# A change to a kernel

A Trainium2 kernel in Tile. Each change is traced through the code before it is run; then its result is given, and at the end why.

## The inputs

From the reference program:

~~~python
D_MODEL = 1024
BATCH = 1
SEQ = 256
DEPTH = 1
MIX_WIDTH = D_MODEL
CONV_WIDTH = MIX_WIDTH // 2
FFT_WIDTH = MIX_WIDTH - CONV_WIDTH
GROUP_DIM = 64
CONV_HEADS = CONV_WIDTH // GROUP_DIM
FFT_GROUPS = FFT_WIDTH // GROUP_DIM
IN_PROJ_WIDTH = 3 * CONV_WIDTH + FFT_WIDTH
CONV_K = 3
MEM_LEN = 256
XATTN_HEADS = 4
XATTN_HEAD_DIM = D_MODEL // XATTN_HEADS
N_EXPERTS = 32
TOP_K = 4
D_EXPERT = D_MODEL
SWIGLU_LIMIT = 7.0
SWIGLU_ALPHA = 1.702
ROW_BLOCK = 128
EPS = 1e-5
DEPTH_2 = 4
N_MIXERS = 3
ROPE_THETA = 500000.0
EPS_2 = 1e-6
Q_BLOCK = 128
MASK_VALUE = -1e30
A_HEADS = 8
A_HEAD_DIM = D_MODEL // A_HEADS // 2
A_V_DIM = 2 * A_HEAD_DIM
A_ROT = A_HEAD_DIM // 4
B_HEADS = 16
B_Q_RANK = 384
B_KV_RANK = 256
B_NOPE = 64
B_ROPE = 32
B_V = 64
C_GROUPS = ((128, 1), (512, 4), (2048, 16))
C_HEADS = 16
C_HEAD_DIM = 64
C_ROT = C_HEAD_DIM // 4
C_BLOCK = 64
FFN_DIM = -(-8 * D_MODEL // (3 * 256)) * 256
N_A = (DEPTH_2 + 2) // 3
N_B = (DEPTH_2 + 1) // 3
N_C = DEPTH_2 // 3
def setup_inputs(seed=0):
    out = dict(first_inputs(seed))
    for name, value in second_inputs(seed + 1).items():
        if name != "x":
            out[name + "_2"] = value
    return out
def setup_inputs(seed=0):
    import zlib
    import numpy as np
    out = dict(_drawn_inputs(seed))
    spreads = {}
    factors = {'norm_xattn': 8.0,
     'b_gate_up': 3.304,
     'b_down': 2.682,
     'final_norm_2': 2.829,
     'a_lambda_q2_2': 3.265,
     'a_subln_2': 3.262,
     'b_q_norm_2': 8.0,
     'b_kv_norm_2': 8.0}
    for name, (base, spread) in spreads.items():
        noise = np.random.default_rng([zlib.crc32(name.encode()), seed]).standard_normal(out[name].shape)
        drawn = base * np.exp(spread * noise) if base else spread * noise
        out[name] = jnp.asarray(drawn.astype(out[name].dtype))
    for name, factor in factors.items():
        out[name] = (out[name] * factor).astype(out[name].dtype)
    return out
~~~

## The kernel

This version passes the check below. Parts that the changes do not touch are left out, as marked.

~~~python
import math
from contextlib import ExitStack
import numpy as np
import concourse.bass as bass
import concourse.tile as tile
from concourse import mybir
F32 = mybir.dt.float32
F32R = mybir.dt.float32r
BF16 = mybir.dt.bfloat16
I32 = mybir.dt.int32
AF = mybir.ActivationFunctionType
OP = mybir.AluOpType
AX = mybir.AxisListType
PSUM = bass.MemoryType.PSUM
D = 1024
S = 256
P = 128
KT = D // P
EPS1 = 1e-5
# ... lines 20 to 26 left out
class Norm:
    def __init__(self, k, rows, g, eps, hh, hl, scale=None):
        self.k, self.rows, self.g, self.eps, self.hh, self.hl, self.scale = k, rows, g, eps, hh, hl, scale
        self.s4 = k.small.tile([P, 2, 2], F32, tag="ss4", name=k.nm("ss4"))
        self.xg = {}
    def add(self, half, acc=None):
        k, nc = self.k, self.k.nc
        sl = slice(half * 512, (half + 1) * 512)
        for t in range(2):
            x = self.rows[t][:, sl]
            if acc is not None:
                if self.scale is None:
                    nc.vector.tensor_tensor(x, acc[t][half], x, op=OP.add)
                else:
                    nc.vector.scalar_tensor_tensor(x, acc[t][half], self.scale[:, t:t + 1], x, op0=OP.mult, op1=OP.add)
            self.xg[half, t] = k.nw.tile([P, 512], F32, tag="xg", name=k.nm("xg"))
            nc.vector.tensor_tensor(self.xg[half, t], x, self.g[:, sl], op=OP.mult)
    def turn(self, half):
        k, nc = self.k, self.k.nc
        ks = slice(half * 4, half * 4 + 4)
        for t in range(2):
            ts = slice(t * P, (t + 1) * P)
            tp = k.bank(k.nm("tp"))
            for j in range(4):
                nc.tensor.transpose(tp[:, j * P:(j + 1) * P], self.xg[half, t][:, j * P:(j + 1) * P], k.ident)
            v = tp.rearrange("p (a b) -> p a b", a=4)
            if self.hl is None:
                nc.scalar.activation(self.hh[half][:, :, ts], v, AF.Copy)
            else:
                k.evac_split(v, self.hh[:, ks, ts], self.hl[:, ks, ts])
        for t in range(2):
            k.squares(self.rows[t][:, half * 512:(half + 1) * 512], self.s4[:, half, t:t + 1])
    def done(self):
        k = self.k
        ss = k.small.tile([P, 2], F32, tag="ss2", name=k.nm("ss2"))
        k.nc.vector.tensor_tensor(ss, self.s4[:, 0, :], self.s4[:, 1, :], op=OP.add)
        return self.hh, self.hl, k.rstd(ss, D, self.eps, w=2)
    def alone(self):
        for half in range(2):
            self.add(half)
            self.turn(half)
        return self.done()
class RawNorm(Norm):
# ... lines 70 to 74 left out
class LastNorm(Norm):
    def add(self, half, acc=None):
# ... lines 77 to 95 left out
class Kernel:
    def __init__(self, tc, A, taps=None):
        self.tc = tc
        self.nc = tc.nc
        self.A = A
# ... lines 101 to 112 left out
    def setup(self, ctx):
        nc, tc, A = self.nc, self.tc, self.A
        self.const = ctx.enter_context(tc.tile_pool(name="const", bufs=1, reuse_waits="tile"))
        self.small = ctx.enter_context(tc.tile_pool(name="small", bufs=4, reuse_waits="tile"))
        self.nw = ctx.enter_context(tc.tile_pool(name="nw", bufs=2, reuse_waits="tile"))
# ... lines 118 to 122 left out
        self.X = [self.const.tile([P, D], F32, name=f"x{t}") for t in range(2)]
# ... lines 124 to 129 left out
    def load(self, *names, cuts=1, inner=RAW, ordered=False):
        tiles = []
# ... lines 132 to 138 left out
        for c in range(cuts):
            for t, src in tiles:
                n = min(inner, src.shape[-1])
                cs = slice(n * c // cuts, n * (c + 1) // cuts)
                to, fr = (v.rearrange("p (k n) -> p k n", n=n)[:, :, cs] for v in (t[:, :src.shape[-1]], src))
                dma = self.nc.sync.dma_start(to, fr)
                if ordered:
                    self.tc.keep_in_program_order(dma)
# ... lines 147 to 153 left out
    def run_ahead(self, *names, ordered=False):
        for n in names:
            self.ahead.append((n, self.load(n, ordered=ordered)[0]))
# ... lines 157 to 182 left out
    def gain(self, ap, n=D, pool=None, tag="gain"):
        t = (pool or self.nw).tile([P, n], F32, tag=tag, bufs=1, name=self.nm("gain"))
        self.nc.sync.dma_start(t, ap.partition_broadcast(P))
        return t
# ... lines 187 to 196 left out
    def norm_T(self, gain_ap, eps, scale=None):
        hh, hl = self.hT_tiles()
        return Norm(self, self.X, self.gain(gain_ap), eps, hh, hl, scale)
# ... lines 200 to 209 left out
    def hT_tiles(self):
        self.both = self.htp.tile([P, KT, 2, S], F32R, tag="hhl", name=self.nm("hhl"))
        return self.both[:, :, 0, :], self.both[:, :, 1, :]
    def phase1(self):
        nc, tc, A = self.nc, self.tc, self.A
        with ExitStack() as ctx:
            self.keep = keep = ctx.enter_context(tc.tile_pool(name="keep1", bufs=1, reuse_waits="tile"))
            self.wsp = ctx.enter_context(tc.tile_pool(name="wsp1", bufs=4, reuse_waits="tile"))
            self.htp = ctx.enter_context(tc.tile_pool(name="htp1", bufs=2, reuse_waits="tile"))
            g_mem = self.gain(A["norm_mem"])
            mem = self.load(("mem",), cuts=2)[0]
            rows = [mem[:, t * D:(t + 1) * D] for t in range(2)]
            self.ahead.append((("w_k", 0), self.load(("w_k", 0), cuts=2, inner=512)[0]))
            for t in range(2):
                nc.sync.dma_start(self.X[t], A["x"][t])
            mh, ml = self.hT_tiles()
            r_m = Norm(self, rows, g_mem, EPS1, mh, ml).alone()[2]
            rb = self.spread(r_m)
            kT = keep.tile([P, KT, S], F32, name="kT")
            def ev_k(ps, f, u):
                nc.vector.tensor_tensor(kT[:, u * 4 + f:u * 4 + f + 2, :], ps, rb[:, None, :].to_broadcast([P, 2, S]), op=OP.mult)
            for u in range(2):
                self.proj_B(self.raw(("w_k", u)), mh, ml, lambda ps, f, u=u: ev_k(ps, f, u))
            g_mix = self.gain(A["norm_mix"])
            hh, hl = self.hT_tiles()
            norm = Norm(self, self.X, g_mix, EPS1, hh, hl)
            for half in range(2):
                for t in range(2):
                    self.squares(self.X[t][:, half * 512:(half + 1) * 512], norm.s4[:, half, t:t + 1])
            r = norm.done()[2]
            for half in range(2):
                sl = slice(half * 512, (half + 1) * 512)
                for t in range(2):
                    norm.xg[half, t] = hn = self.nw.tile([P, 512], F32, tag="xg", name=self.nm("hn"))
                    nc.vector.scalar_tensor_tensor(hn, self.X[t][:, sl], r[:, t:t + 1], g_mix[:, sl], op0=OP.mult, op1=OP.mult)
                norm.turn(half)
            with ExitStack() as mctx:
                h = self.mixer(mctx, hh, hl)
            with ExitStack() as mctx:
                return self.xattn(mctx, h, kT, (mh, ml, r_m))
    def flush(self):
        todo, self.later = self.later, []
        for f in todo:
            f()
    def blocks(self, unit, acc, hh, hl, k0, nk, ncol, first, last):
        u3 = unit[:, :nk * ncol].rearrange("p (k n) -> p k n", k=nk)
        step = 2 if ncol > 384 else 1024 // ncol
        def piece(s0, n):
            ns, w = min(step, nk - s0), min(512, ncol - n)
            wh, wl = self.split(u3[:, s0:s0 + ns, n:n + w], (ns, w))
            for s in range(ns):
                k = k0 + s0 + s
                for t in range(2):
                    ts = slice(t * P, (t + 1) * P)
                    self.mm3(acc[t][n // 512][:, :w], hh[:, k, ts], hl[:, k, ts], wh[:, s, :], wl[:, s, :],
                             first and s0 + s == 0, last and s0 + s == nk - 1)
        return [[lambda s0=s0, n=n: piece(s0, n) for s0 in range(0, nk, step)] for n in range(0, ncol, 512)]
    def proj_A(self, *args):
        banks = self.blocks(*args)
        n = sum(map(len, banks))
        for i, fs in enumerate(zip(*banks)):
            for j, f in enumerate(fs):
                f()
                if i * len(banks) + j == min(1, n - 1):
                    self.flush()
    def finish(self, banks, acc, norm):
        first, second = banks
        for f in first:
            f()
        norm.add(0, acc)
        h = (len(second) + 1) // 2
        for f in second[:h]:
            f()
        norm.turn(0)
        for f in second[h:]:
            f()
        norm.add(1, acc)
        norm.turn(1)
        return norm.done()
    def proj_B(self, unit, hh, hl, evac):
        u3 = unit.rearrange("p (k n) -> p k n", k=KT)
        for half in range(2):
            ps = self.bank(self.nm("pb"))
            for f in range(2):
                c = half * 256 + f * P
                wh, wl = self.split(u3[:, :, c:c + P], (KT, P))
                o = ps[:, f * S:(f + 1) * S]
                for k in range(KT):
                    self.mm3(o, wh[:, k, :], wl[:, k, :], hh[:, k, :], hl[:, k, :], k == 0, k == KT - 1)
            evac(ps.rearrange("p (f s) -> p f s", f=2), half * 2)
    def banks(self, nn=2):
        by_n = [[self.bank(self.nm("acc")) for _ in range(2)] for _ in range(nn)]
        return [[b[t] for b in by_n] for t in range(2)]
    def mixer(self, ctx, hh, hl):
        nc, tc, A = self.nc, self.tc, self.A
        X = self.X
# ... lines 306 to 316 left out
        self.proj_A(self.raw(("w_in", 0)), acc, hh, hl, 0, KT, 512, True, True)
# ... lines 318 to 326 left out
        self.proj_B(self.raw(("w_in", 1)), hh, hl, ev_c)
# ... lines 328 to 340 left out
        self.proj_B(self.raw(("w_in", 2)), hh, hl, ev_v)
# ... lines 342 to 372 left out
        self.proj_B(self.raw(("w_in", 3)), hh, hl, ev_b)
# ... lines 374 to 379 left out
        return self.finish(banks, acc, self.norm_T(A["norm_xattn"], EPS1, r_c))
    def feature_rstd(self, sq, n):
# ... lines 382 to 387 left out
        return self.rstd(ps[:, 0:2], n, EPS1, w=2)
    def resid(self, acc, r, ns=(0, 1)):
        nc = self.nc
        for n in ns:
            for t in range(2):
                xs = self.X[t][:, n * 512:(n + 1) * 512]
# ... lines 394 to 397 left out
    def xattn(self, ctx, h, kT, memory):
        nc, tc, A = self.nc, self.tc, self.A
        m = ctx.enter_context(tc.tile_pool(name="xa", bufs=1, reuse_waits="tile"))
        w2 = ctx.enter_context(tc.tile_pool(name="xw", bufs=2, reuse_waits="tile"))
        qT = self.keep.tile([P, KT, S], F32, tag="q", name="qT")
        vt = m.tile([P, 2, D], F32, tag="vt", name="vt")
# ... lines 404 to 410 left out
        nc.sync.dma_start(self.br, A["b_router"].partition_broadcast(P))
        nc.sync.dma_start(self.iota, A["iota"].partition_broadcast(P))
        nc.sync.dma_start(self.tab, A["pick"])
        nc.sync.dma_start(self.tri, A["tri"])
        hh, hl, r = h
        r16 = m.tile([P, 2], F32, name="r16")
        nc.vector.tensor_scalar(r16, r, 1.0 / 16.0, None, op0=OP.mult)
        for u in range(2):
            self.proj_B(self.raw(("w_q", u)), hh, hl,
                        lambda ps, f, u=u: nc.scalar.activation(qT[:, u * 4 + f:u * 4 + f + 2, :], ps, AF.Copy))
        oh, ol = self.hT_tiles()
        pTs = []
        for h in range(4):
            tp = self.bank(self.nm("tpx"))
            ps = self.bank(self.nm("sc"))
            for t in range(2):
                for j in range(2):
                    f = h * 2 + j
                    nc.tensor.matmul(ps[:, t * S:(t + 1) * S], qT[:, f, t * P:(t + 1) * P], kT[:, f, :],
                                     start=j == 0, stop=j == 1)
            mx = self.small.tile([P, 2], F32, tag="mx", name=self.nm("mx"))
            nc.vector.tensor_reduce(mx, ps.rearrange("p (t s) -> p t s", t=2), axis=AX.X, op=OP.max)
# ... lines 433 to 467 left out
        norm = RawNorm(self, self.X, self.gain(A["norm_ffn"]), EPS1, [hT[:, 0:4, :], hT[:, 4:8, :]], None)
# ... lines 469 to 475 left out
        norm.add(0, acc)
        second[0]()
        norm.turn(0)
        second[1]()
        norm.add(1, acc)
        logits(0)
        norm.turn(1)
        logits(1)
        return norm, lps
    def moe(self, after, routed):
        nc, tc, A = self.nc, self.tc, self.A
        X = self.X
        with ExitStack() as ctx:
# ... lines 489 to 492 left out
            w2 = ctx.enter_context(tc.tile_pool(name="moew", bufs=2, reuse_waits="tile"))
            units = [("w_moe", e0 + i, u) for e0 in range(0, 32, 2)
                     for i, u in ((0, 0), (0, 1), (0, 2), (0, 3), (1, 0), (1, 1), (1, 2), (1, 3), (0, 4), (1, 4), (0, 5), (1, 5))]
            self.run_ahead(*units[:7], ordered=True)
            br, iota, tab = self.br, self.iota, self.tab
            braw = w2.tile([P, 2, 512], F32, tag="xt", name="braw")
            self.tc.keep_in_program_order(nc.sync.dma_start(braw, A["b_gu"]))
# ... lines 500 to 502 left out
            self.run_ahead(*units[7:9], ordered=True)
            norm, lps = routed
            hs = m.tile([P, 2, D], F32, name="htok")
            r = norm.done()[2]
            for t in range(2):
                nc.vector.scalar_tensor_tensor(hs[:, t, :], X[t], r[:, t:t + 1], norm.g, op0=OP.mult, op1=OP.mult)
# ... lines 509 to 525 left out
            nc.vector.tensor_reduce(need, gt, axis=AX.X, op=OP.add)
# ... lines 527 to 538 left out
            nc.vector.tensor_reduce(sm, wt, axis=AX.X, op=OP.add)
# ... lines 540 to 566 left out
            def gate_up(e, xt, c0, part=None):
                pg = self.bank(self.nm("pg"))
                pu = self.bank(self.nm("pu"))
                for b, ps in ((0, pg), (1, pu)):
                    def add_bias():
                        at, v = slice(e // 4 % 4 * 32, e // 4 % 4 * 32 + 32), e % 4 * 2 + b
# ... lines 573 to 583 left out
                    if b == 0:
                        gs = self.nw.tile([P, 512], F32, tag="junk", bufs=1, name=self.nm("gs"))
                        nc.vector.tensor_scalar(gs, pg, 7.0, None, op0=OP.min)
                        sg = self.nw.tile([P, 512], F32, tag="xg", name=self.nm("sg"))
                        nc.scalar.activation(sg, gs, AF.Sigmoid, scale=1.702)
                        nc.vector.tensor_tensor(gs, gs, sg, op=OP.mult)
                us = self.nw.tile([P, 512], F32, tag="xg", name=self.nm("us"))
                nc.vector.tensor_scalar(us, pu, 7.0, -7.0, op0=OP.min, op1=OP.max)
                nc.vector.scalar_tensor_tensor(us, us, 1.0, gs, op0=OP.add, op1=OP.mult)
# ... lines 593 to 595 left out
                at = w2.tile([P, 4, P], F32, tag="at", bufs=3, name=self.nm("at"))
                nc.scalar.activation(at, tp.rearrange("p (c r) -> p c r", c=4), AF.Copy)
                return at
            def bias_down():
# ... lines 600 to 604 left out
                for t in range(2):
                    for n in range(2):
                        ps = self.bank(self.nm("pbd"))
                        nc.tensor.matmul(ps, wT[:, t * P:(t + 1) * P], bdn[:, n * 512:(n + 1) * 512], start=True, stop=True)
                        xs = X[t][:, n * 512:(n + 1) * 512]
# ... lines 610 to 618 left out
            for p in range(16):
                G, xt, part = nxt
                e0 = p * 2
                if p == 10:
                    bdn = w2.tile([32, D], F32, tag="xt", name="bdn")
                    nc.sync.dma_start(bdn, A["b_down"])
                at = [gate_up(e0 + i, xt, i * CAP, part if e0 + i == 0 else None) for i in range(2)]
                if p == 1:
# ... lines 627 to 630 left out
                    nc.vector.tensor_reduce(cmax, ps[:, 0:32], axis=AX.X, op=OP.max)
# ... lines 632 to 639 left out
                if after and p == 14:
                    gain = self.gain(A["attn_norm"][0])
                    g_fin = w2.tile([P, D], F32, tag="xt", name="gfin")
                    nc.sync.dma_start(g_fin, A["norm_final"].partition_broadcast(P))
                elif after and p == 15:
                    nc.vector.tensor_tensor(gain, gain, g_fin, op=OP.mult)
# ... lines 646 to 656 left out
                py = [self.bank(self.nm("py")) for _ in range(2)]
                for u in range(2):
                    ends = u == 1 and e0 == 30
                    w = self.load(*(("w_moe", e0 + i, 4 + u) for i in range(2)), cuts=2) if ends else \
                        [self.raw(("w_moe", e0 + i, 4 + u)) for i in range(2)]
                    w = [v.rearrange("p (k n) -> p k n", k=4) for v in w]
                    for n, k in [(n, k) for k0 in (0, 2) for n in range(2) for k in (k0, k0 + 1)] if ends else \
                            [(n, k) for n in range(2) for k in range(4)]:
                        for i in range(2):
                            nc.tensor.matmul(py[n][i * 64:(i + 1) * 64, :], at[i][:, k, u * 64:(u + 1) * 64],
                                             w[i][:, k, n * 512:(n + 1) * 512],
                                             start=u == 0 and k == 0, stop=u == 1 and k == 3)
                for n in range(2):
                    yh, yl = (w2.tile([P, 512], F32R, tag=y, bufs=1, name=self.nm(y)) for y in ("yh", "yl"))
                    self.evac_split(py[n], yh, yl, scale=wr_)
                    for t in range(2):
                        ps = self.bank(self.nm("pc"))
                        for part, y in enumerate((yh, yl)):
                            nc.tensor.matmul(ps, sp[:, t * P:(t + 1) * P], y, start=part == 0, stop=part == 1)
                        xs = X[t][:, n * 512:(n + 1) * 512]
                        nc.vector.tensor_tensor(xs, ps, xs, op=OP.add)
                if p == 12:
                    self.run_ahead(*units[156:164])
                    self.overflow(cnt, wov, hs)
            self.ring = [self.rawp] * 3
            self.unit_no = 0
            self.run_ahead(*after)
            return gain if after else None
    def overflow(self, cnt, wov, hs):
        nc, tc, A = self.nc, self.tc, self.A
        X, ones = self.X, self.ones
        wd = A["scratch"]
        pool = self.ring[self.unit_no % len(self.ring)]
        self.unit_no += 1
        wcol = self.small.tile([P, 2, 1], F32, tag="ovc", bufs=1, name="ovc")
        most = nc.values_load(cnt[0:1, 0:1], min_val=0, max_val=S)
        with tc.If(most > CAP):
            nc.gpsimd.dma_start(wd, wov)
            big = pool.tile([P, RAW], F32, tag="raw", name="ovb")
            hT, aT = (big[:, c:c + 1024].rearrange("p (k s) -> p k s", k=KT) for c in (0, 1024))
            act, w = big[:, 2048:3072], big[:, 3072:4096]
            def turn(src, dst):
                for half in range(2):
                    tp = self.bank(self.nm("ovp"))
                    for c in range(4):
                        k = half * 4 + c
                        nc.tensor.transpose(tp[:, c * P:(c + 1) * P], src[:, k * P:(k + 1) * P], self.ident)
                    nc.scalar.activation(dst[:, half * 4:half * 4 + 4, :], tp.rearrange("p (c r) -> p c r", c=4), AF.Copy)
            for t in range(2):
                turn(hs[:, t, :], hT)
                with tc.For_i(0, 32, 1) as e:
                    nc.gpsimd.dma_start(wcol, wd[:, :, bass.ds(e, 1)])
                    def product(lhs, u0, bias):
                        ps = [self.bank(self.nm("pg")) for _ in range(2)]
                        if bias is not None:
                            b = self.nw.tile([P, D], F32, tag="gain", bufs=1, name=self.nm("ovb"))
# ... lines 713 to 738 left out
                    for n in range(2):
                        xs = X[t][:, n * 512:(n + 1) * 512]
                        nc.vector.scalar_tensor_tensor(xs, ps[n], wcol[:, t, :], xs, op0=OP.mult, op1=OP.add)
    def ffn(self, i, h, nxt):
        nc, A = self.nc, self.A
        hh, hl, r = h
        both = self.both
        wo = {}
        rb = None
        def gate_up(j):
# ... lines 749 to 751 left out
            def product(ps, w, f, ks):
                for k in ks:
                    nc.tensor.matmul(ps, w[0][:, k, :], both[:, k].rearrange("p a s -> p (a s)"), start=k == 0, stop=False)
                    nc.tensor.matmul(ps[:, 0:S], w[1][:, k, :], hh[:, k, :], start=False, stop=k == KT - 1)
# ... lines 756 to 801 left out
        norm = nxt()
        norm.scale = r
        n0, n1 = self.blocks(*d)
        e0, e1 = self.blocks(*down(10, acc, *a))
        return self.finish([n0 + e0, n1 + e1], acc, norm)
    def project(self, unit, hh, hl, nk, ncol):
        ps = [[self.bank(self.nm("pj"))] for _ in range(2)]
        self.proj_A(unit, ps, hh, hl, 0, nk, ncol, True, True)
# ... lines 810 to 823 left out
    def exp_rows(self, src, dst, scale, sm):
# ... lines 825 to 827 left out
        nc.vector.tensor_reduce(mx[:, :n], src, axis=AX.X, op=OP.max)
        self.exp_max(src, dst, scale, mx, sm)
    def exp_max(self, src, dst, scale, mx, sm):
        nc = self.nc
        n = src.shape[1]
        nb = self.small.tile([P, 2], F32, tag="nb", name=self.nm("nb"))
        nc.vector.tensor_scalar(nb[:, :n], mx[:, :n], -scale, None, op0=OP.mult)
        for s in range(n):
            nc.scalar.activation(dst[:, s, :], src[:, s, :], AF.Exp, bias=nb[:, s:s + 1], scale=scale,
                                 accum_out=sm[:, s:s + 1])
    def out_proj(self, names, oh, ol, nxt):
        acc = self.banks()
        norm = nxt()
        self.proj_A(self.raw(names + (0,)), acc, oh, ol, 0, 4, 1024, True, False)
        banks = self.blocks(self.raw(names + (1,)), acc, oh, ol, 4, 4, 1024, False, True)
        return self.finish(banks, acc, norm)
    def preload(self, func, after):
        j = self.small.tile([P, 1], F32, tag="pl", name=self.nm("pl"))
        self.nc.scalar.activation(j, after, func)
    def transposed_heads(self, src, ident, w, n, dst, t):
        nc = self.nc
        for b0 in range(0, n, 4):
            nb = min(4, n - b0)
            tp = self.bank(self.nm("tpq"))
            for b in range(nb):
                nc.tensor.transpose(tp[:w, b * P:(b + 1) * P], src[:, (b0 + b) * w:(b0 + b + 1) * w], ident)
            nc.scalar.activation(dst[:w, b0:b0 + nb, t * P:(t + 1) * P],
                                 tp[:w, :nb * P].rearrange("p (a b) -> p a b", a=nb), AF.Copy)
    plan_a = """F F F F F F F F F F S0 F F S1 T0 F V0 F S2 T1 F V1 O0 F S3 T2 F V2 O1 F T3 F V3 O2 F F F S4 O3 F S5 T4 F V4
        W S6 T5 V5 O4 W S7 T6 V6 O5 W T7 V7 O6 W"""
    def attn_a(self, ctx, i, h, nxt):
        nc, tc, A = self.nc, self.tc, self.A
        w1 = ctx.enter_context(tc.tile_pool(name=f"aa{i}", bufs=1, reuse_waits="tile"))
        w2 = ctx.enter_context(tc.tile_pool(name=f"ab{i}", bufs=2, reuse_waits="tile"))
        j = i // 3
        linit = 0.8 - 0.6 * math.exp(-0.3 * i)
        lv = w1.tile([P, 4, 64], F32, name=self.nm("lv"))
        for n in range(4):
            nc.sync.dma_start(lv[:, n, :], A["a_lambda"][j, n].partition_broadcast(P))
        sub = w1.tile([P, 1], F32, name=self.nm("sub"))
        nc.sync.dma_start(sub, A["a_subln"][j])
        hh, hl, r = h
        lp = w1.tile([P, 2, 64], F32, name=self.nm("lp"))
        nc.vector.tensor_tensor(lp, lv[:, 0:2, :], lv[:, 2:4, :], op=OP.mult)
        ls = w1.tile([P, 2], F32, name=self.nm("ls"))
        nc.vector.tensor_reduce(ls, lp, axis=AX.X, op=OP.add)
        nc.scalar.activation(ls, ls, AF.Exp)
        nlam = w1.tile([P, 1], F32, name=self.nm("nlam"))
        nc.vector.tensor_tensor(nlam, ls[:, 1:2], ls[:, 0:1], op=OP.subtract)
        nc.vector.tensor_scalar(nlam, nlam, -linit, None, op0=OP.add)
        nc.vector.tensor_scalar(sub, sub, 1.0 - linit, None, op0=OP.mult)
        oh, ol = self.hT_tiles()
        def proj(half):
            qT, kT = (w2.tile([P, 4, S], F32, tag=f"T{c}", name=self.nm("qkT")) for c in range(2))
            v = w2.tile([P, 2, 512], F32, tag="v", name=self.nm("v"))
            def ev_qk(ps, dst):
# ... lines 884 to 891 left out
            evs = (lambda ps: ev_qk(ps, qT), lambda ps: ev_qk(ps, kT), ev_v)
            return (qT, kT, v), [self.pieces(("a_qkv", j, half * 3 + c), hh, hl, KT, 512, ev) for c, ev in enumerate(evs)]
        def scores(qT, kT, p):
            tp = self.bank(self.nm("tpp"))
            ps = [self.bank(self.nm("sc")) for _ in range(2)]
            for t in range(2):
                for s in range(2):
                    sl = slice(s * 64, (s + 1) * 64)
                    nc.tensor.matmul(ps[s][:, t * S:(t + 1) * S], qT[sl, p, t * P:(t + 1) * P], kT[sl, p, :],
# ... lines 901 to 948 left out
        plan = self.plan_a.split()
        turns, outs, state = {}, {}, {}
        fill = [f for u in f0 + f1 for f in u]
        norm = None
        for step in plan:
            if step == "F":
                fill.pop(0)()
                continue
            if step == "W":
                if norm is None:
                    acc = self.banks()
                    norm = nxt()
                    wo = [f for fs in zip(*self.blocks(self.raw(("a_wo", j, 0)), acc, oh, ol, 0, 4, 1024, True, False)) for f in fs]
                wo.pop(0)()
                continue
            p = int(step[1])
            qT, kT, v = (t0, t1)[p // 4]
            if step[0] == "S":
                turns[p], state[p] = scores(qT, kT, p % 4)
            elif step[0] == "T":
                turns[p] = turns[p]()
            elif step[0] == "V":
                outs[p] = values(turns[p], state[p], v, p % 4, p)
            else:
                outs[p]()
        assert not fill and not wo
        self.later.append(outs[7])
        self.preload(AF.Silu, state[7][1][:, 0:1])
        self.flush()
        banks = self.blocks(self.raw(("a_wo", j, 1)), acc, oh, ol, 4, 4, 1024, False, True)
        return self.finish(banks, acc, norm)
    def pieces(self, name, hh, hl, nk, ncol, evac):
        state = []
        n = -(-nk // (2 if ncol > 384 else 1024 // ncol))
        def piece(i):
            if i == 0:
                ps = [[self.bank(self.nm("pj"))] for _ in range(2)]
                state.append((ps, self.blocks(self.raw(name), ps, hh, hl, 0, nk, ncol, True, True)[0]))
            ps, fs = state[0]
            fs[i]()
            if i == min(1, n - 1):
                self.flush()
            if i == n - 1:
                evac([p[0] for p in ps])
        return [lambda i=i: piece(i) for i in range(n)]
    def pair_out(self, pT, v, oh, ol, hp):
        nc = self.nc
        po = self.bank(self.nm("po"))
        for kt in range(2):
            for s in range(2):
                nc.tensor.matmul(po[s * 64:(s + 1) * 64, 0:S], v[:, kt, (hp * 2 + s) * 64:(hp * 2 + s + 1) * 64],
                                 pT[s][:, kt, :], start=kt == 0, stop=kt == 1)
        self.evac_split(po[:, 0:S], oh, ol)
    def attn_b(self, ctx, i, h, nxt):
        nc, tc, A = self.nc, self.tc, self.A
        w1 = ctx.enter_context(tc.tile_pool(name=f"ba{i}", bufs=1, reuse_waits="tile"))
        w2 = ctx.enter_context(tc.tile_pool(name=f"bb{i}", bufs=2, reuse_waits="tile"))
        gq = w1.tile([P, 5], F32, name="gq")
        nc.sync.dma_start(gq, A["b_norms"])
        hh, hl, r = h
# ... lines 1009 to 1011 left out
        def latent(ps, t, w, k0, nk):
# ... lines 1013 to 1019 left out
            def turn():
                ts = slice(t * P, (t + 1) * P)
# ... lines 1022 to 1024 left out
                for k in range(nk):
                    self.evac_split(tp[:, k * P:(k + 1) * P], lh[:, k0 + k, ts], ll[:, k0 + k, ts], scale=gq[:, k0 + k:k0 + k + 1])
            self.later.append(turn)
        ps = self.project(self.raw(("b_wa0",)), hh, hl, KT, 288)
# ... lines 1029 to 1034 left out
        ps = self.project(self.raw(("b_wa1",)), hh, hl, KT, 384)
# ... lines 1036 to 1038 left out
        oh, ol = self.hT_tiles()
        ukv = self.raw(("b_wkvb",))
        NH = 4
# ... lines 1042 to 1044 left out
        def proj(qd):
            kT = w2.tile([96, NH, S], F32, tag="kT", name=self.nm("kT"))
            qT = w2.tile([96, NH, S], F32, tag="qT", name=self.nm("qT"))
            ps = self.project(ukv[:, qd * 1024:(qd + 1) * 1024], *kvl, 2, 512)
            v = w2.tile([P, 2, 256], F32, tag="v", name=self.nm("v"))
            for t in range(2):
# ... lines 1051 to 1053 left out
                self.later.append(lambda k=k, t=t: self.transposed_heads(k.rearrange("p h d -> p (h d)"), self.ident, 96, NH, kT, t))
                nc.scalar.activation(v[:, t, :], ps[t][:, 256:512], AF.Copy)
            ps = self.project(self.raw(("b_wqb", qd)), lh, ll, 3, 384)
            for t in range(2):
# ... lines 1058 to 1060 left out
                self.later.append(lambda q=q, t=t: self.transposed_heads(q.rearrange("p h d -> p (h d)"), self.ident, 96, NH, qT, t))
            self.flush()
            return qT, kT, v
        def heads(qd, qT, kT, v):
            for hp in range(2):
                pTs = []
                for s in range(2):
                    h = hp * 2 + s
                    ps = self.bank(self.nm("sc"))
                    for t in range(2):
                        nc.tensor.matmul(ps[:, t * S:(t + 1) * S], qT[:, h, t * P:(t + 1) * P], kT[:, h, :], start=True, stop=True)
# ... lines 1072 to 1084 left out
                g = qd * 2 + hp
                self.pair_out(pTs, v, oh[:, g, :], ol[:, g, :], hp)
# ... lines 1087 to 1094 left out
    def attn_c(self, ctx, i, h, nxt):
        nc, tc, A = self.nc, self.tc, self.A
        w1 = ctx.enter_context(tc.tile_pool(name=f"ca{i}", bufs=1, reuse_waits="tile"))
        w2 = ctx.enter_context(tc.tile_pool(name=f"cb{i}", bufs=2, reuse_waits="tile"))
        mask = w1.tile([P, 2, 512], F32, name="mask")
        nc.sync.dma_start(mask, A["c_mask"])
        hh, hl, r = h
        oh, ol = self.hT_tiles()
        def proj(qd):
            qT = w2.tile([P, 6, S], F32, tag="qT", name=self.nm("qT"))
            kT = w2.tile([P, 6, S], F32, tag="kT", name=self.nm("kT"))
            v = w2.tile([P, 2, 3, 256], F32, tag="v", name=self.nm("v"))
            for g in range(3):
                ps = self.project(self.raw(("c_qk", qd, g)), hh, hl, KT, 512)
                for t in range(2):
                    q = w2.tile([P, 512], F32, tag="q", bufs=4, name=self.nm("q"))
                    nc.scalar.activation(q, ps[t], AF.Copy, scale=r[:, t:t + 1])
                    self.rope(q.rearrange("p (h d) -> p h d", h=8)[:, :, 0:16], self.rope_a[:, t], 16)
                    def turn(q=q, g=g, t=t):
                        tp = self.bank(self.nm("tpq"))
                        for b in range(4):
                            nc.tensor.transpose(tp[:, b * P:(b + 1) * P], q[:, b * P:(b + 1) * P], self.ident)
                        t4 = tp.rearrange("p (a b) -> p a b", a=4)
                        nc.scalar.activation(qT[:, g * 2:g * 2 + 2, t * P:(t + 1) * P], t4[:, 0:2, :], AF.Copy)
                        nc.scalar.activation(kT[:, g * 2:g * 2 + 2, t * P:(t + 1) * P], t4[:, 2:4, :], AF.Copy)
                    self.later.append(turn)
            for n0, nn, name in ((0, 512, "c_v0"), (512, 256, "c_v1")):
                ps = self.project(self.raw((name, qd)), hh, hl, KT, nn)
                for t in range(2):
                    nc.scalar.activation(v[:, t].rearrange("p g n -> p (g n)")[:, n0:n0 + nn], ps[t][:, :nn], AF.Copy,
                                         scale=r[:, t:t + 1])
            return qT, kT, v
        def heads(qd, qT, kT, v):
            for hp in range(2):
                pTs = []
                for s in range(2):
                    pT = w2.tile([P, 2, 4, P], F32, tag="pT", name=self.nm("pT"))
                    for t in range(2):
                        ts = slice(t * P, (t + 1) * P)
                        sl = slice(s * 64, (s + 1) * 64)
                        ps = self.bank(self.nm("sc"))
                        for g in range(3):
                            o = ps[:, 0:256] if g == 0 else ps[:, 128 + g * P:256 + g * P]
                            nc.tensor.matmul(o, qT[sl, g * 2 + hp, ts], kT[sl, g * 2 + hp, :] if g == 0 else kT[sl, g * 2 + hp, ts],
                                             start=True, stop=True)
                        pr = w2.tile([P, 1, 512], F32, tag="pr", name=self.nm("pr"))
                        mx = self.small.tile([P, 2], F32, tag="mx", name=self.nm("mx"))
                        nc.vector.tensor_tensor_reduce(out=pr[:, 0, :], in0=ps, in1=mask[:, t, :], op0=OP.add, op1=OP.max,
                                                       scale=1.0, scalar=-3.0e38, accum_out=mx[:, 0:1])
                        sm = self.small.tile([P, 2], F32, tag="sm", name=self.nm("sm"))
                        self.exp_max(pr, pr, 0.125, mx, sm)
                        rs = self.small.tile([P, 1], F32, tag="rs1", name=self.nm("rs"))
                        nc.vector.reciprocal(rs, sm[:, 0:1])
                        nc.vector.tensor_scalar(pr[:, 0, :], pr[:, 0, :], rs, None, op0=OP.mult)
                        tp = self.bank(self.nm("tpp"))
                        for b in range(4):
                            nc.tensor.transpose(tp[:, b * P:(b + 1) * P], pr[:, 0, b * P:(b + 1) * P], self.ident)
                        nc.scalar.activation(pT[:, t], tp.rearrange("p (b q) -> p b q", b=4), AF.Copy)
                    pTs.append(pT)
                po = self.bank(self.nm("po"))
                for t in range(2):
                    for b in range(4):
                        for s in range(2):
                            h = hp * 2 + s
                            g, kt = ((0, b) if b < 2 else (b - 1, t))
                            nc.tensor.matmul(po[s * 64:(s + 1) * 64, t * P:(t + 1) * P], v[:, kt, g, h * 64:(h + 1) * 64],
                                             pTs[s][:, t, b, :], start=b == 0, stop=b == 3)
                g = qd * 2 + hp
                self.evac_split(po[:, 0:S], oh[:, g, :], ol[:, g, :])
            return sm
        prev = proj(0)
# ... lines 1166 to 1171 left out
    def block2(self, layers, start):
        nc, tc, A = self.nc, self.tc, self.A
        X = self.X
        with ExitStack() as ctx:
            self.wsp = ctx.enter_context(tc.tile_pool(name="wsp3", bufs=4, reuse_waits="tile"))
            self.htp = ctx.enter_context(tc.tile_pool(name="htp3", bufs=2, reuse_waits="tile"))
            self.w1 = ctx.enter_context(tc.tile_pool(name="w1", bufs=1, reuse_waits="tile"))
            self.w2 = ctx.enter_context(tc.tile_pool(name="w2", bufs=2, reuse_waits="tile"))
            self.rope_a = self.w1.tile([P, 2, 2, 16], F32, name="rope_a")
            nc.sync.dma_start(self.rope_a, A["rope_a"])
            self.rope_b = self.w1.tile([P, 2, 2, 32], F32, name="rope_b")
            nc.sync.dma_start(self.rope_b, A["rope_b"])
            if start is not None:
                h = self.two_norms(start)
            else:
                h = self.norm_T(A["attn_norm"][layers[0]], EPS2).alone()
            for n, i in enumerate(layers):
                with ExitStack() as lctx:
                    attn = (self.attn_a, self.attn_b, self.attn_c)[i % 3]
                    h = attn(lctx, i, h, lambda: self.norm_T(A["ffn_norm"][i], EPS2))
                with ExitStack() as lctx:
                    self.wf = lctx.enter_context(tc.tile_pool(name=f"ffn{i}", bufs=2, reuse_waits="tile"))
                    if n + 1 < len(layers):
                        nxt = lambda: self.norm_T(A["attn_norm"][layers[n + 1]], EPS2)
                    else:
                        nxt = lambda: LastNorm(self, X, self.gain(A["final_norm_2"]), EPS2, None, None)
                    h = self.ffn(i, h, nxt)
    def two_norms(self, gain):
        nc, X = self.nc, self.X
        hh, hl = self.hT_tiles()
        norm = Norm(self, X, gain, EPS1, hh, hl)
        r1 = norm.alone()[2]
        with self.tc.tile_pool(name="gfin", bufs=1, reuse_waits="tile") as pool:
            g_fin = self.gain(self.A["norm_final"], pool=pool)
            s4 = self.small.tile([P, 2, 2], F32, tag="ss4", name=self.nm("ss4"))
            for half in range(2):
                sl = slice(half * 512, (half + 1) * 512)
                for t in range(2):
                    x = X[t][:, sl]
                    nc.vector.scalar_tensor_tensor(x, x, r1[:, t:t + 1], g_fin[:, sl], op0=OP.mult, op1=OP.mult)
                    self.squares(x, s4[:, half, t:t + 1])
        ss = self.small.tile([P, 2], F32, tag="ss2", name=self.nm("ss2"))
        nc.vector.tensor_tensor(ss, s4[:, 0, :], s4[:, 1, :], op=OP.add)
        r = self.small.tile([P, 2], F32, tag="r12", name=self.nm("r12"))
        nc.vector.tensor_tensor(r, r1, self.rstd(ss, D, EPS2, w=2), op=OP.mult)
        return hh, hl, r
    def run(self, phases, layers):
        tc, nc, A = self.tc, self.nc, self.A
        with ExitStack() as ctx:
            self.setup(ctx)
            if 1 not in phases:
                for t in range(2):
                    nc.sync.dma_start(self.X[t], A["x"][t])
            with ExitStack() as wide:
                if 1 in phases or 2 in phases:
                    self.spare = wide.enter_context(tc.tile_pool(name="rawx", bufs=2, reuse_waits="tile"))
                    self.ring = [self.rawp] * 3 + [self.spare] * 2
                if 1 in phases:
                    routed = self.phase1()
                start = None
                if 2 in phases:
                    start = self.moe([("a_qkv", 0, n) for n in range(3)] if 3 in phases else [], routed)
# ... lines 1234 to 1236 left out
            else:
                for t in range(2):
                    nc.sync.dma_start(A["out"][t], self.X[t])
# ... lines 1240 to 1242 left out
def kmajor(w):
    k, n = w.shape
    return w.reshape(k // P, P, n).transpose(1, 0, 2)
def units(w, ku, nu):
    k, n = w.shape
    a = kmajor(w).reshape(P, k // P // ku, ku, n // nu, nu)
    return a.transpose(3, 1, 0, 2, 4).reshape(-1, P, ku * nu)
def layout(inp):
    g = {k: np.asarray(v) for k, v in inp.items()}
    order = slot_order()
    A = {}
    A["ident"] = np.eye(P, dtype=np.float32)
    A["x"] = g["x"][0][order].reshape(2, P, D)
    A["mem"] = g["mem"][0].reshape(2, P, D).transpose(1, 0, 2).reshape(P, 2 * D)
# ... lines 1257 to 1260 left out
    A["w_in"] = np.concatenate([units(w[:, c:c + 512], 8, 512) for c in (1536, 512, 1024, 0)])
    w = g["w_out"][0]
    A["w_out"] = np.concatenate([units(w[512:], 4, 1024), units(w[:512], 4, 1024)])
    A["w_k"] = units(g["w_k"][0], 8, 512)
    A["w_q"] = units(g["w_q"][0], 8, 512)
    A["w_v"] = units(g["w_v"][0], 4, 1024)
    A["w_o"] = units(g["w_o"][0], 4, 1024)
    A["conv_w"] = g["conv_w"][0].reshape(3, 4, P).transpose(2, 0, 1)
    A["g_conv_out"] = g["g_conv_out"][0].reshape(4, P).T
    A["g_fft_out"] = g["g_fft_out"][0].reshape(4, P).T
    A["norm_ffn"] = g["norm_ffn"][0]
    A["g_ffn"] = g["norm_ffn"][0].reshape(KT, P).T
    A["w_router"] = kmajor(g["w_router"][0])
    A["b_router"] = g["b_router"][0]
    A["b_gate_up"] = g["b_gate_up"][0].reshape(32, 4, 512).transpose(1, 0, 2).reshape(P, 512)
    w = g["b_gate_up"][0].reshape(2, 4, 4, 2, 2, 512).transpose(1, 2, 3, 4, 0, 5).reshape(64, 2, 512)
# ... lines 1277 to 1280 left out
    A["pick"][:, 16] = p % 2
    A["pick"][:, 17] = 1 - p % 2 * 2
    A["b_down"] = g["b_down"][0]
    gu = g["w_gate_up"][0].reshape(32, 2, 4, P, 2, 1024).transpose(0, 4, 1, 3, 2, 5).reshape(32, 4, P, 4096)
    dn = g["w_down"][0].reshape(32, 2, 4, P, 1024).transpose(0, 1, 3, 2, 4).reshape(32, 2, P, 4096)
    A["w_moe"] = np.concatenate([gu, dn], 1)
    A["tri"] = np.triu(np.ones((P, P), np.float32), 1)
    A["iota"] = np.arange(CAP, dtype=np.float32)
    A["norm_final"] = g["norm_final"]
    A["attn_norm"] = g["attn_norm_2"]
    A["ffn_norm"] = g["ffn_norm_2"]
    A["final_norm_2"] = g["final_norm_2"]
    A["a_qkv"] = np.stack([np.concatenate([units(w[:, c:c + 512], 8, 512) for c in (0, 1024, 2048, 512, 1536, 2560)])
                           for w in g["a_w_qkv_2"]])
    A["a_wo"] = np.stack([units(w, 4, 1024) for w in g["a_w_o_2"]])
    A["a_lambda"] = np.stack([g[f"a_lambda_{n}_2"] for n in ("q1", "q2", "k1", "k2")], 1)
    A["a_subln"] = g["a_subln_2"][:, :, None]
    w = g["b_w_a_2"][0]
    A["b_wa0"] = kmajor(w[:, 384:672]).reshape(P, -1)
    A["b_wa1"] = kmajor(w[:, 0:384]).reshape(P, -1)
    A["b_norms"] = np.concatenate([g["b_q_norm_2"][0].reshape(3, P), g["b_kv_norm_2"][0].reshape(2, P)]).T
    A["b_wqb"] = units(g["b_w_qb_2"][0], 3, 384)
    w = g["b_w_kvb_2"][0].reshape(256, 4, 4, 2, 64).transpose(0, 1, 3, 2, 4).reshape(256, 2048)
    A["b_wkvb"] = units(w, 2, 512).transpose(1, 0, 2).reshape(P, -1)
    A["b_wo"] = units(g["b_w_o_2"][0], 4, 1024)
    w = g["c_w_qkv_2"][0].reshape(D, 3, 3, 4, 256)
    A["c_qk"] = np.stack([np.stack([units(w[:, i, 0:2, q].reshape(D, 512), 8, 512)[0] for i in range(3)]) for q in range(4)])
    wv = w[:, :, 2].transpose(2, 0, 1, 3).reshape(4, D, 768)
    A["c_v0"] = np.stack([units(wv[q][:, :512], 8, 512)[0] for q in range(4)])
    A["c_v1"] = np.stack([units(wv[q][:, 512:], 8, 256)[0] for q in range(4)])
    A["c_wo"] = units(g["c_w_o_2"][0], 4, 1024)
    A["f_gu"] = np.stack([units(w.reshape(D, 2, 11, 256).transpose(0, 2, 1, 3).reshape(D, 5632), 8, 512) for w in g["f_w_gu_2"]])
    w = g["f_w_out_2"].reshape(4, 22, P, D)
    A["f_out"] = np.zeros((4, 6, P, 4096), np.float32)
    A["f_out"][:, :5] = w[:, :20].reshape(4, 5, 4, P, D).transpose(0, 1, 3, 2, 4).reshape(4, 5, P, 4096)
    A["f_out"][:, 5, :, :2048] = w[:, 20:].transpose(0, 2, 1, 3).reshape(4, P, 2048)
    rows = order.reshape(2, P)
    for name, n in (("rope_a", 16), ("rope_b", 32)):
        inv = np.float32(500000.0) ** (-np.arange(0, n, 2, dtype=np.float32) / np.float32(n))
        ang = np.arange(S, dtype=np.float32)[:, None] * inv[None, :].astype(np.float32)
        co, si = np.cos(ang), np.sin(ang)
        tab = np.stack([np.concatenate([co, co], 1), np.concatenate([-si, si], 1)], 1)
        A[name] = tab[rows].transpose(1, 0, 2, 3).astype(np.float32)
    near = np.abs(order[:, None] - order[None, :]) <= 64
    m4 = order[:, None] % 4 == order[None, :] % 4
    m16 = order[:, None] % 16 == order[None, :] % 16
    ok = np.stack([np.concatenate([near[t * P:(t + 1) * P], m4[t * P:(t + 1) * P, t * P:(t + 1) * P],
                                   m16[t * P:(t + 1) * P, t * P:(t + 1) * P]], 1) for t in range(2)], 1)
    A["c_mask"] = np.where(ok, 0.0, -1e30).astype(np.float32)
    s = np.arange(S)
    ang = 2 * np.pi * ((order[:, None] * order[None, :]) % S) / S
    cs = np.concatenate([np.cos(ang), np.sin(ang)], 1) / 128.0
    A["dft_s"] = cs.reshape(2, P, 512).transpose(1, 0, 2).astype(np.float32)
# ... lines 1334 to 1341 left out
def build(nc, shapes, taps=None, phases=(1, 2, 3), layers=(0, 1, 2, 3)):
    A = {n: nc.dram_tensor(f"in_{n}", s, F32, kind="ExternalInput").ap() for n, s in shapes.items()}
    A["out"] = nc.dram_tensor("out_x", (2, P, D), F32, kind="ExternalOutput").ap()
    A["scratch"] = nc.dram_tensor("scratch", (P, 2, 32), F32, kind="Internal").ap()
    T = {n: nc.dram_tensor(f"tap_{n}", s, F32, kind="ExternalOutput").ap() for n, s in (taps or {}).items()}
    with tile.TileContext(nc) as tc:
        Kernel(tc, A, T).run(phases, layers)
def kernel(**inputs):
# ... lines 1350 to 1355 left out
    y = r.results[0]["out_x"].reshape(S, D)
    out = np.empty((1, S, D), np.float32)
    out[0, slot_order()] = y
    return out
~~~

## The check

Each version is built for the chip and then run in the instruction-level simulator with its race detector on. The run must end, and the outputs must be finite and agree with the reference within bounds. A version can fail by a data race, a semaphore race, a deadlock, NaN or inf, wrong values, a read of memory that it has not written, or a refusal by the build. The simulator fills memory that was never written with NaN and refuses most reads of bytes that still belong to an earlier tile. Tile gives a tile its slot at its first write; tiles of one tag take their slots in the order in which the code first writes them, while other ready work may be reordered; a deadlock over slots is found when the kernel is built. The race detector takes semaphore waits and drains, with what follows from them, as order. Queue order serves between TensorE's matmuls and transposes, except in the row-tile case below; on another engine it does not order a compute instruction's write after an earlier compute instruction's read, whatever the distance. It also counts as data races, when nothing orders them, two engines on one PSUM bank and 32-partition quadrant, reads included; two matmuls from different row tiles of one tiling mode into one bank and quadrant; and two Pool instructions in which different Q7 cores both read or both write the same 16 partitions, the cores being counted from each operand's start partition. A wait on an engine's compute instruction covers its earlier compute instructions. Most reads of SBUF or PSUM bytes last written under another tensor's name are refused, padding included.

## Change 1, to the kernel above

~~~diff
--- before.py
+++ after.py
@@ -1131,12 +1131,12 @@
                     pT = w2.tile([P, 2, 4, P], F32, tag="pT", name=self.nm("pT"))
                     for t in range(2):
                         ts = slice(t * P, (t + 1) * P)
-                        sl = slice(s * 64, (s + 1) * 64)
                         ps = self.bank(self.nm("sc"))
-                        for g in range(3):
+                        for g in (1, 0, 2):
                             o = ps[:, 0:256] if g == 0 else ps[:, 128 + g * P:256 + g * P]
-                            nc.tensor.matmul(o, qT[sl, g * 2 + hp, ts], kT[sl, g * 2 + hp, :] if g == 0 else kT[sl, g * 2 + hp, ts],
-                                             start=True, stop=True)
+                            i, half = (s if g < 2 else 2) * 2 + hp, s if g == 0 else 1 - s
+                            sl = slice(half * 64, (half + 1) * 64)
+                            nc.tensor.matmul(o, qT[sl, i, ts], kT[sl, i, :] if g == 0 else kT[sl, i, ts], start=True, stop=True)
                         pr = w2.tile([P, 1, 512], F32, tag="pr", name=self.nm("pr"))
                         mx = self.small.tile([P, 2], F32, tag="mx", name=self.nm("mx"))
                         nc.vector.tensor_tensor_reduce(out=pr[:, 0, :], in0=ps, in1=mask[:, t, :], op0=OP.add, op1=OP.max,
@@ -1304,7 +1304,10 @@
     A["b_wkvb"] = units(w, 2, 512).transpose(1, 0, 2).reshape(P, -1)
     A["b_wo"] = units(g["b_w_o_2"][0], 4, 1024)
     w = g["c_w_qkv_2"][0].reshape(D, 3, 3, 4, 256)
-    A["c_qk"] = np.stack([np.stack([units(w[:, i, 0:2, q].reshape(D, 512), 8, 512)[0] for i in range(3)]) for q in range(4)])
+    wh = w.reshape(D, 3, 3, 4, 4, 64)
+    A["c_qk"] = np.stack([np.stack([units(np.concatenate(
+        [wh[:, g, c, q, hp * 2 + s] for c in range(2) for hp in range(2) for g, s in gs], 1), 8, 512)[0]
+        for gs in (((0, 0), (1, 0)), ((1, 1), (0, 1)), ((2, 1), (2, 0)))]) for q in range(4)])
     wv = w[:, :, 2].transpose(2, 0, 1, 3).reshape(4, D, 768)
     A["c_v0"] = np.stack([units(wv[q][:, :512], 8, 512)[0] for q in range(4)])
     A["c_v1"] = np.stack([units(wv[q][:, 512:], 8, 256)[0] for q in range(4)])
~~~

### Trace

1. The hunks, in order.
Hunk 1, in `heads` of `attn_c`: the common `sl` goes away. The loop over `g` runs in the order 1, 0, 2, and each matmul takes its own unit `i` and its own 64-partition `half` of `qT` and `kT`. It touches the `ps` bank, `qT`, `kT` and the TensorE row groups. No tag, pool, semaphore or shape changes.
Hunk 2, in `layout`: `wh` is a six-dimensional view of the same weight, and `A["c_qk"]` packs its columns in another order. It touches host data only.

2. Host shapes. `w` is (1024, 3, 3, 4, 256), and `wh` splits the 256 into 4 heads of 64. For one unit the list runs over 2 values of `c`, 2 of `hp` and 2 pairs in `gs`, which gives 8 blocks of (1024, 64), or 512 columns concatenated. `units(..., 8, 512)[0]` is then (128, 4096), as before. There are three units per `q` and four `q`, so the shape of `c_qk` is unchanged. `self.raw(("c_qk", qd, g))` still finds indices 0 to 2, and this closes on the shape arithmetic.

3. Does each read find the head that it wants? In `proj`, unit u gives 512 columns. `turn` transposes blocks of 128 and copies `t4[:, 0:2, :]` to `qT[:, g * 2:g * 2 + 2, ...]` and `t4[:, 2:4, :]` to `kT`. So `qT[:, 2u + hp]` holds `gs[0]` on partitions 0-63 and `gs[1]` on partitions 64-127, and `kT` the same.
Unit 0 holds (g0, s0) low and (g1, s0) high. Unit 1 holds (g1, s1) low and (g0, s1) high. Unit 2 holds (g2, s1) low and (g2, s0) high.

4. The reads by hand, with `i, half = (s if g < 2 else 2) * 2 + hp, s if g == 0 else 1 - s`.
- s=0, g=1: unit 0, half 1, which is (g1, s0).
- s=0, g=0: unit 0, half 0, which is (g0, s0).
- s=0, g=2: unit 2, half 1, which is (g2, s0).
- s=1, g=1: unit 1, half 0, which is (g1, s1).
- s=1, g=0: unit 1, half 1, which is (g0, s1).
- s=1, g=2: unit 2, half 0, which is (g2, s1).
All six agree, and `hp * 2 + s` is the head within the 256 columns, as in the former slice. The rotary step treats all 8 heads of a unit alike (`h=8`, `[:, :, 0:16]`), so the permutation does not disturb it. The values are the intended ones.

5. Do the other consumers still match? `v` comes from `c_v0` and `c_v1`, which still use `w`, and the value matmul indexes `v[:, kt, g, h * 64:(h + 1) * 64]` by the true g. The score columns `o` depend on g alone: g=0 takes 0:256, g=1 takes 256:384 and g=2 takes 384:512. The mask is laid out near, m4, m16 in the same columns. Nothing moves there.

6. Operand legality. `qT[sl, i, ts]` is [64, 128] and `kT[sl, i, :]` is [64, 256]. Both start on partition 0 or both on 64, so the row position agrees between the two operands. The largest `i` is 2*2+1 = 5, within the 6 of `[P, 6, S]`. All six slots are written by `turn` under the same tensor names; the lines that call the pending `turn`s before `heads` are left out, but the change does not alter them. Unit 2 was read at its g=2 turn before and still is.

7. PSUM bits. Each matmul has `start=True, stop=True` on its own columns, so a later one clears bits in the bank but not data, and none of the three accumulates. The reordering of g does no harm on this account.

8. Which row groups write `ps`? Before the change `sl` was `slice(s * 64, (s + 1) * 64)`, fixed for all three g, so one bank received matmuls from one row tile only. After it, with contraction 64:
- s=0: g=1 on rows 64-127, g=0 on rows 0-63, g=2 on rows 64-127.
- s=1: g=1 on rows 0-63, g=0 on rows 64-127, g=2 on rows 0-63.
All three write `ps`, one `self.bank` taken before the loop. The 512 fp32 columns of `ps` are 2 KiB per partition, exactly one bank. The output of each is 128 partitions, all four quadrants. So two consecutive matmuls come from different row tiles of one tiling mode (64 rows by 128 columns) and land in one bank and quadrant.

9. Does anything order them? Would disjoint columns help? The Trainium skill's PSUM page says that different row tiles may not access one bank at the same time, that software must synchronise them, and that two such writes raise a collision. It counts by bank and quadrant, not by address, so columns 256:384 against 0:256 are no defence.
Queue order is the remaining candidate. The TensorE page says that matmuls in distinct row groups start about 4 ns apart and run concurrently, so issue order does not keep their writes apart. The check likewise excepts row tiles from queue order.

10. Could a semaphore wait fall between them? The operands of the second matmul are `qT` and `kT`, written by ScalarE from the transposes in `turn`. A wait on that ScalarE work covers events earlier than the first matmul into this `ps`, not that matmul itself. The next instruction that depends on the score matmuls is `tensor_tensor_reduce` reading `ps`, and it comes after all three. Between g=1 and g=0 the code has no other engine in the chain.
Tile gives two TensorE instructions on one bank queue order only, and its safety over PSUM excepts exactly this case. The pair therefore stays unordered.

11. The rest of the trip: t=0 and t=1 take fresh banks, and each repeats the same alternation for both `s`, both `hp` and all four `qd`. The middle trip (s=1, t=0) and the last (s=1, t=1) show the row tiles 0, 64, 0. By contrast `scores` in `attn_a` keeps `ps[s]` in two banks, one per row half.

12. Weighing. The permutation and the indexing agree, the shapes hold, and no space changes. The fault is the alternation of row tiles inside one bank. It is present on every schedule, from the first call of `heads` in `attn_c`, with no wait between the matmuls. Wrong values would follow only from a collision, and the repacked data is itself correct. The forecast is a data race on PSUM between the g=1 and g=0 score matmuls, with g=0 against g=2 the next pair.

Verdict before the run: it fails with a data race (chance of passing: 4 in 100).

### Result

The version failed with a data race.

~~~text
PsumBankConflict: PSUM bank conflict (core 0): PE WRITE(sc_2392_12057) and the earlier PE WRITE(sc_2392_12057) both use PSUM bank 3, partitions 0-31, and nothing orders them: the earlier instruction is PE instruction #6669 and engine PE is only synchronized with PE instructions through #6588. PSUM collision: two Tensor Engine matmuls from different row tiles (stationary operands at SBUF partitions 64 and 0, tiling mode 64x128) write the same PSUM bank quadrant (partitions 0-127 and 0-127) without ordering. The PE array runs different row tiles of one tiling mode concurrently; on trn2 this is NRT error 1004 (PSUM_COLLISION) at 4 or more fp32 columns per matmul and silently wrong sums at 1-2 columns.
Prior Instruction I-12058 :  PE Matmult out=[dt.float32@sc_2392_12057_set+256:[[512, 128], [1, 128]]] in=[dt.float32@kT_2314_11628_set+98304:[[1536, 64], [1, 128]], dt.float32@qT_2313_11627_set+98304:[[1536, 64], [1, 128]]] start_tensor_calc=True stop_tensor_calc=True tile_size=(64, 128) tile_position=(64, 0) 
Current Instruction I-12059 :  PE Matmult out=[dt.float32@sc_2392_12057_set:[[512, 128], [1, 256]]] in=[dt.float32@kT_2314_11628_set:[[1536, 64], [1, 256]], dt.float32@qT_2313_11627_set:[[1536, 64], [1, 128]]] start_tensor_calc=True stop_tensor_calc=True tile_size=(64, 128) tile_position=(0, 0)  update:S[PE_49]+=2
~~~

## Trying a fix

Steps 8 to 10 found it: I-12058 is g=1, s=0, tile_position (64, 0), columns 256 on; I-12059 is g=0 at (0, 0). Both write sc_2392_12057 in bank 3. A repair must give each row tile its own bank and let the masked maximum read both.

~~~diff
--- before.py
+++ after.py
@@ -1132,7 +1132,7 @@
                     for t in range(2):
                         ts = slice(t * P, (t + 1) * P)
-                        ps = self.bank(self.nm("sc"))
+                        ps = [self.bank(self.nm("sc")) for _ in range(2)]
                         for g in (1, 0, 2):
-                            o = ps[:, 0:256] if g == 0 else ps[:, 128 + g * P:256 + g * P]
+                            o = ps[0][:, 0:256] if g == 0 else ps[1][:, 128 + g * P:256 + g * P]
                             i, half = (s if g < 2 else 2) * 2 + hp, s if g == 0 else 1 - s
                             sl = slice(half * 64, (half + 1) * 64)
@@ -1140,6 +1140,9 @@
                         pr = w2.tile([P, 1, 512], F32, tag="pr", name=self.nm("pr"))
                         mx = self.small.tile([P, 2], F32, tag="mx", name=self.nm("mx"))
-                        nc.vector.tensor_tensor_reduce(out=pr[:, 0, :], in0=ps, in1=mask[:, t, :], op0=OP.add, op1=OP.max,
-                                                       scale=1.0, scalar=-3.0e38, accum_out=mx[:, 0:1])
+                        for c in range(2):
+                            cs = slice(c * 256, (c + 1) * 256)
+                            nc.vector.tensor_tensor_reduce(out=pr[:, 0, cs], in0=ps[c][:, cs], in1=mask[:, t, cs], op0=OP.add, op1=OP.max,
+                                                           scale=1.0, scalar=-3.0e38, accum_out=mx[:, c:c + 1])
+                        nc.vector.tensor_tensor(mx[:, 0:1], mx[:, 0:1], mx[:, 1:2], op=OP.max)
                         sm = self.small.tile([P, 2], F32, tag="sm", name=self.nm("sm"))
                         self.exp_max(pr, pr, 0.125, mx, sm)
~~~

Bank ps[0] receives only g=0 from half s; ps[1] receives g=1 and g=2 from half 1-s, so no bank sees two row tiles. The two reductions read only written columns, and their maxima meet before exp_max. Each trip takes one more PSUM bank: three with the transpose, likely within the rotation, since the output accumulators should come later. The left-out bank helper and slot order are the remaining risk, a small one. Chance of passing: 90 in 100.

The patched version passed the check.

The patched version passed, so the race is gone and the repacked columns agree with the reference within bounds; it was not run on a chip. The patch cures the fault: the row halves still alternate from `g` to `g`, now in separate banks. It gives up one more PSUM bank and two more VectorE instructions per trip. Its bank forecast guessed at the left-out `bank` helper, and the build and the run found no deadlock. The try's "must give each row tile its own bank" is too strict: a wait between the row tiles' matmuls in one bank would also order them.

## Why change 1 failed

The rule is on the Trainium skill's PSUM page: different row tiles may not write one bank and quadrant unsynchronised, and disjoint columns do not separate them. Before the change `sl = slice(s * 64, (s + 1) * 64)` held for all three `g`, so each bank had a single row tile and queue order served.

A chip would be harmed too: the PSUM page measured error 1004 on trn2 for this pattern at 4 or more columns, and these matmuls write 128 and 256. This kernel on a chip: not run.

The trace in hindsight. Step 8 decided it, with step 9; the message also bears out step 10, that no wait falls between.

Step 6 is false in "the lines that call the pending `turn`s before `heads` are left out". They are printed: `project` calls `proj_A`, which calls `self.flush()` at its second piece, so the g=2 turns run in the `c_v0` projection before `proj` returns.

The unit contents of steps 3 and 4 recount correctly, and the patched version keeps that packing and passed the comparison of values. Steps 2 and 11 lean on `raw` and `bank`, whose bodies are left out.

To carry over. When a change lets matmuls with fewer than 128 contraction rows start on different partitions, list the row start of every matmul into each PSUM bank. Two different row tiles of one tiling mode in one bank and quadrant need a wait or an explicit drain between them or separate banks, even on disjoint columns.
